# A change to a kernel

A Trainium2 kernel in Tile. Each change is traced through the code before it is run; then its result is given, and at the end why.

## The inputs

From the reference program:

~~~python
D_MODEL = 2048
BATCH = 1
SEQ = 256
DEPTH = 2
N_META = 16
MIX_WIDTH = D_MODEL
V_DIM = 128
QK_NOPE = 128
QK_ROPE = 64
QK_DIM = QK_NOPE + QK_ROPE
ATT_HEADS = (MIX_WIDTH // 2) // V_DIM
ATT_WIDTH = ATT_HEADS * V_DIM
Q_LORA = 512
KV_LORA = 256
HY_WIDTH = MIX_WIDTH - ATT_WIDTH
HY_ORDER = 2
SHORT_CONV = 3
FILT_EMB = 33
FILT_BANDS = (FILT_EMB - 1) // 2
FILT_ORDER = 64
DECAY_TARGET = 1e-2
FAST_DECAY_PCT = 0.3
SLOW_DECAY_PCT = 1.5
D_FF = -(-8 * D_MODEL // (3 * 256)) * 256
ROPE_THETA = 10000.0
Q_BLOCK = 128
EPS = 1e-6
IN_COLS = Q_LORA + KV_LORA + QK_ROPE + (HY_ORDER + 1) * HY_WIDTH
kernel_name = 'hybrid_mla_hyena_encoder'
_drawn_inputs = setup_inputs
def setup_inputs(seed: int = 0) -> dict:
    key = jax.random.key(seed)
    ks = jax.random.split(key, 32)
    def nrm(k, shape, scale):
        return jax.random.normal(k, shape, jnp.float32) * scale
    return {
        'x': nrm(ks[0], (BATCH, SEQ, D_MODEL), 1.0),
        'meta_tokens': nrm(ks[1], (N_META, D_MODEL), 1.0),
        'norm_mix_g': 1.0 + nrm(ks[2], (DEPTH, D_MODEL), 0.02),
        'w_in': nrm(ks[3], (DEPTH, D_MODEL, IN_COLS), D_MODEL ** -0.5),
        'q_lat_g': 1.0 + nrm(ks[4], (DEPTH, Q_LORA), 0.02),
        'kv_lat_g': 1.0 + nrm(ks[5], (DEPTH, KV_LORA), 0.02),
        'w_uq': nrm(ks[6], (DEPTH, Q_LORA, ATT_HEADS * QK_DIM), Q_LORA ** -0.5),
        'w_ukv': nrm(ks[7], (DEPTH, KV_LORA, ATT_HEADS * (QK_NOPE + V_DIM)), KV_LORA ** -0.5),
        'q_norm_g': 1.0 + nrm(ks[8], (DEPTH, QK_DIM), 0.02),
        'k_norm_g': 1.0 + nrm(ks[9], (DEPTH, QK_DIM), 0.02),
        'conv_w': nrm(ks[10], (DEPTH, SHORT_CONV, (HY_ORDER + 1) * HY_WIDTH), SHORT_CONV ** -0.5),
        'conv_b': nrm(ks[11], (DEPTH, (HY_ORDER + 1) * HY_WIDTH), 0.02),
        'filt_w1': nrm(ks[12], (DEPTH, FILT_EMB, FILT_ORDER), FILT_EMB ** -0.5),
        'filt_b1': nrm(ks[13], (DEPTH, FILT_ORDER), 0.1),
        'filt_freq1': 1.0 + nrm(ks[14], (DEPTH, FILT_ORDER), 0.1),
        'filt_w2': nrm(ks[15], (DEPTH, FILT_ORDER, FILT_ORDER), FILT_ORDER ** -0.5),
        'filt_b2': nrm(ks[16], (DEPTH, FILT_ORDER), 0.1),
        'filt_freq2': 1.0 + nrm(ks[17], (DEPTH, FILT_ORDER), 0.1),
        'filt_w3': nrm(ks[18], (DEPTH, FILT_ORDER, 2 * HY_WIDTH), FILT_ORDER ** -0.5),
        'hy_skip': nrm(ks[19], (DEPTH, HY_WIDTH), 1.0),
        'attn_out_g': 1.0 + nrm(ks[20], (DEPTH, ATT_WIDTH), 0.02),
        'hy_out_g': 1.0 + nrm(ks[21], (DEPTH, HY_WIDTH), 0.02),
        'w_out': nrm(ks[22], (DEPTH, MIX_WIDTH, D_MODEL), MIX_WIDTH ** -0.5),
        'norm_ffn_g': 1.0 + nrm(ks[23], (DEPTH, D_MODEL), 0.02),
        'w_gate': nrm(ks[24], (DEPTH, D_MODEL, D_FF), D_MODEL ** -0.5),
        'w_up': nrm(ks[25], (DEPTH, D_MODEL, D_FF), D_MODEL ** -0.5),
        'w_down': nrm(ks[26], (DEPTH, D_FF, D_MODEL), D_FF ** -0.5),
    }
def setup_inputs(seed=0):
    import zlib
    import numpy as np
    out = dict(_drawn_inputs(seed))
    spreads = {}
    factors = {'q_lat_g': 4.885,
     'q_norm_g': 5.168,
     'k_norm_g': 4.579,
     'attn_out_g': 3.438,
     'hy_out_g': 3.797,
     'norm_ffn_g': 3.564}
    for name, (base, spread) in spreads.items():
        noise = np.random.default_rng([zlib.crc32(name.encode()), seed]).standard_normal(out[name].shape)
        drawn = base * np.exp(spread * noise) if base else spread * noise
        out[name] = __import__('jax').numpy.asarray(drawn.astype(out[name].dtype))
    for name, factor in factors.items():
        out[name] = (out[name] * factor).astype(out[name].dtype)
    return out
~~~

## The kernel

This version passes the check below.

~~~python
import math
from contextlib import ExitStack
import concourse.bass as bass
import concourse.tile as tile
from concourse import mybir
from concourse.masks import make_identity
from concourse._compat import with_exitstack
F32 = mybir.dt.float32
F32R = mybir.dt.float32r
AF = mybir.ActivationFunctionType
ALU = mybir.AluOpType
AX = mybir.AxisListType
P = 128
T = 272
NM = 16
KT = 16
NL = 2
DFF_T = 44
FF_CHUNKS = ((0, 16), (16, 16), (32, 12))
HEADS = 8
EPS = 1e-6
SCALE = 192.0 ** -0.5
C_GM, C_GF, C_GQL, C_GKL = 0, 16, 32, 36
C_QN, C_QR, C_QRS, C_KN, C_KR, C_KRS = 38, 39, 40, 41, 42, 43
C_W0, C_W1, C_W2, C_CB = 44, 68, 92, 116
C_AG, C_HG = 140, 148
C_B1, C_F1, C_B2, C_F2 = 156, 157, 158, 159
C_T0 = 160
NP = 161
TS = 306
NR = 18
RAW_BUFS = 3
SPLIT_W = 512
SPLIT_BUFS = 6
HEAP = 112
GB = 3
CHAINS = ("dma", "hi", "lo")
PREP = 2
NEARLY = 2
QV = 3
SCHED = (
    dict(lat=1, nets=0, pair=(4, 4, 11, 11), tab=16, conv=(14, 15, 17, 18), gq=1, gp=2, gt=3, gl=1, gw=2, gm=1, gf=3, gk=2, gu=3, gy=2, uw=(1, 3), fe=1),
    dict(lat=0, nets=0, pair=(2, 6, 9, 11), tab=14, conv=(12, 17, 17, 22), gq=2, gp=2, gt=1, gl=1, gw=2, gm=1, gf=1, gk=2, gu=2, gy=2, uw=(1,), fe=1),
)
@with_exitstack
def tile_hybrid_encoder(ctx: ExitStack, tc: tile.TileContext, a: dict):
    nc = tc.nc
    PS = bass.MemoryType.PSUM
    cpool = ctx.enter_context(tc.tile_pool(name="cpool", bufs=1))
    heap = ctx.enter_context(tc.tile_pool(name="heap", bufs=HEAP))
    rawp = ctx.enter_context(tc.tile_pool(name="rawp", bufs=RAW_BUFS))
    hip = ctx.enter_context(tc.tile_pool(name="hip", bufs=SPLIT_BUFS))
    lop = ctx.enter_context(tc.tile_pool(name="lop", bufs=SPLIT_BUFS))
    smallp = ctx.enter_context(tc.tile_pool(name="smallp", bufs=24))
    remp = ctx.enter_context(tc.tile_pool(name="remp", bufs=4))
    psg = ctx.enter_context(tc.tile_pool(name="psg", bufs=GB, space=PS))
    psa = ctx.enter_context(tc.tile_pool(name="psa", bufs=8 - GB, space=PS))
    MM = nc.tensor.matmul
    TR = nc.tensor.transpose
    chains = {}
    def chain(key, bi):
        if key in CHAINS:
            if key in chains:
                tc.add_manual_dep(
                    bi.ins, chains[key],
                    mybir.DependencyInfo(mybir.DependencyClass.NoSync, mybir.DependencyReason.DATA),
                    reason="stream order")
            chains[key] = bi.ins.name
        return bi
    uid = [0]
    def nm(s):
        uid[0] += 1
        return f"{s}_{uid[0]}"
    def HT(name, dt=F32):
        return heap.tile([P, T], dt, tag="t1", name=nm(name))
    def SM(name):
        return smallp.tile([P, 1], F32, tag="s1", name=nm(name))
    def PG(name):
        return psg.tile([P, 512], F32, tag="g", name=nm(name))
    def PA(name):
        return psa.tile([P, 512], F32, tag="a", name=nm(name))
    ident = cpool.tile([P, P], F32, name="ident")
    make_identity(nc, ident)
    ones = cpool.tile([P, P], F32, name="ones")
    nc.gpsimd.memset(ones, 1.0)
    epsb = cpool.tile([P, 1], F32, name="epsb")
    nc.gpsimd.memset(epsb, EPS)
    par = cpool.tile([P, NL * NP], F32, name="par")
    nc.scalar.dma_start(out=par, in_=a["par"])
    cosT = cpool.tile([P, T], F32, name="cosT")
    sinT = cpool.tile([P, T], F32, name="sinT")
    def pc(l, c):
        return par[:, l * NP + c : l * NP + c + 1]
    hq = [cpool.tile([P, 4, T], F32, name=f"h{q}") for q in range(4)]
    h = [hq[m // 4][:, m % 4, :] for m in range(KT)]
    def split(hi, lo, src, g=None, chained=False, pool=False):
        if g is None:
            h_ = nc.scalar.copy(out=hi, in_=src)
            l_ = (nc.gpsimd if pool else nc.vector).tensor_tensor(
                out=lo, in0=src, in1=hi.bitcast(F32), op=ALU.subtract)
            if chained:
                chain("hi", h_)
                if not pool:
                    chain("lo", l_)
        else:
            nc.scalar.activation(hi, src, AF.Copy, scale=g)
            nc.vector.scalar_tensor_tensor(
                out=lo, in0=src, scalar=g, in1=hi.bitcast(F32), op0=ALU.mult, op1=ALU.subtract
            )
    def load(src, rows, width, name):
        t = HT(name)
        nc.sync.dma_start(out=t[:rows, :width], in_=src)
        return t
    def load_raw(src, ncols, name):
        raw = rawp.tile([P, 2048], F32, tag="raw", name=nm(name))
        chain("dma", nc.sync.dma_start(out=raw[:, :ncols], in_=src))
        return raw
    class Parts:
        def __init__(self, src, ncols, name, pool=()):
            self.tiles, self.name = [], name
            if src is None:
                return
            raw = load_raw(src, ncols, name)
            for c in range(0, ncols, SPLIT_W):
                self.more(raw, c, min(SPLIT_W, ncols - c), c // SPLIT_W in pool)
        def more(self, raw, c, w, pool=False):
            hi = hip.tile([P, SPLIT_W], F32R, tag="hi", name=nm(self.name + "h"))
            lo = lop.tile([P, SPLIT_W], F32R, tag="lo", name=nm(self.name + "l"))
            split(hi[:, :w], lo[:, :w], raw[:, c : c + w], chained=True, pool=pool)
            self.tiles.append((hi, lo))
        def at(self, c, n=P):
            hi, lo = self.tiles[c // SPLIT_W]
            o = c % SPLIT_W
            return hi[:, o : o + n], lo[:, o : o + n]
    def mm3(ps, lh, ll, rh, rl, first, last):
        MM(ps, lhsT=lh, rhs=rh, start=first, stop=False)
        MM(ps, lhsT=lh, rhs=rl, start=False, stop=False)
        MM(ps, lhsT=ll, rhs=rh, start=False, stop=last)
    def gemm_tile(ps, src, nk, xs, t0, name, pool=()):
        parts = Parts(src, nk * P, name, pool)
        for k in range(nk):
            wh, wl = parts.at(k * P)
            xh, xl = xs[k]
            mm3(ps[:, : T - t0], wh, wl, xh[:, t0:T], xl[:, t0:T], k == 0, k == nk - 1)
    def rstd(acc, n, t0, name, more=None):
        w = slice(t0, T)
        ps = PA(name + "s")
        MM(ps[:, : T - t0], lhsT=ones, rhs=acc[:, w], start=True, stop=more is None)
        if more is not None:
            MM(ps[:, : T - t0], lhsT=ones, rhs=more[:, w], start=False, stop=True)
        t = HT(name + "r")
        rsqrt(t, HT(name + "r0"), HT(name + "m"), ps[:, : T - t0], w, n)
        return t
    def rsqrt(t, r0, m, psw, w, n):
        nc.scalar.activation(t[:, w], psw, AF.Ln, bias=epsb[:, 0:1], scale=1.0 / n)
        nc.scalar.activation(r0[:, w], t[:, w], AF.Exp, scale=-0.5)
        nc.vector.tensor_scalar(out=m[:, w], in0=psw, scalar1=1.0 / n, scalar2=EPS,
                                op0=ALU.mult, op1=ALU.add)
        nc.scalar.activation(t[:, w], r0[:, w], AF.Square)
        nc.vector.scalar_tensor_tensor(out=t[:, w], in0=t[:, w], scalar=-0.5, in1=m[:, w],
                                       op0=ALU.mult, op1=ALU.mult)
        nc.vector.scalar_tensor_tensor(out=t[:, w], in0=t[:, w], scalar=1.5, in1=r0[:, w],
                                       op0=ALU.add, op1=ALU.mult)
    class Sum2:
        def __init__(self, name):
            self.acc = self.more = None
            self.name = name
        def add(self, src, t0=0, eng=None, pool_sq=False):
            w = slice(t0, T)
            sq = HT(self.name + "q")
            if pool_sq:
                nc.gpsimd.tensor_tensor(out=sq[:, w], in0=src, in1=src, op=ALU.mult)
            else:
                nc.scalar.activation(sq[:, w], src, AF.Square)
            if self.acc is None:
                self.acc = sq
            else:
                (eng or nc.gpsimd).tensor_tensor(out=self.acc[:, w], in0=self.acc[:, w], in1=sq[:, w], op=ALU.add)
    class Normed:
        def __init__(self, l, gcol, t0, name):
            self.l, self.gcol, self.t0, self.name = l, gcol, t0, name
            self.x = []
            self.sum = Sum2(name)
        def split(self, m):
            w = slice(self.t0, T)
            hi, lo = HT(self.name + "h", F32R), HT(self.name + "l", F32R)
            split(hi[:, w], lo[:, w], h[m][:, w], pc(self.l, self.gcol + m))
            self.x.append((hi, lo))
        def square(self, m):
            self.sum.add(h[m][:, self.t0 : T], self.t0)
        def add(self, m):
            self.split(m)
            self.square(m)
        def rstd(self):
            return rstd(self.sum.acc, 2048, self.t0, self.name, self.sum.more)
    TWO_PI = 2.0 * math.pi
    TP_HI = 6.28125
    TP_LO = TWO_PI - TP_HI
    MAGIC = 1.5 * 2.0 ** 23
    last_fn = [None]
    def ln_exp_tables():
        with tc.issue_after(last_fn[0].ins):
            nc.scalar.preload_act_table_set("natural_log_exp_and_others")
    fw = cpool.tile([64, NL * P], F32, name="fw")
    zT = cpool.tile([64, T], F32, name="zT")
    st = [[cpool.tile([P, TS], F32R, name=f"st{i}_{l}") for i in range(2)] for l in range(NL)]
    def sine(ps, l, cb, cf):
        x, k = HT("sx"), HT("sk")
        x, k = x[:64], k[:64]
        nc.vector.tensor_scalar(out=x, in0=ps, scalar1=pc(l, cb)[:64], scalar2=pc(l, cf)[:64],
                                op0=ALU.add, op1=ALU.mult)
        nc.vector.tensor_scalar(out=k, in0=x, scalar1=1.0 / TWO_PI, scalar2=MAGIC,
                                op0=ALU.mult, op1=ALU.add)
        nc.vector.tensor_scalar(out=k, in0=k, scalar1=MAGIC, scalar2=None, op0=ALU.subtract)
        nc.vector.scalar_tensor_tensor(out=x, in0=k, scalar=-TP_HI, in1=x, op0=ALU.mult, op1=ALU.add)
        nc.vector.scalar_tensor_tensor(out=x, in0=k, scalar=-TP_LO, in1=x, op0=ALU.mult, op1=ALU.add)
        nc.vector.tensor_scalar(out=x, in0=x, scalar1=3.1415925, scalar2=-3.1415925,
                                op0=ALU.min, op1=ALU.max)
        last_fn[0] = nc.scalar.activation(k, x, AF.Sin)
        return k
    def filter_nets():
        h1, h2 = [], []
        for l in range(NL):
            ps = PA("f1")
            MM(ps[:64, :T], lhsT=fw[:33, l * P : l * P + 64], rhs=zT[:33], start=True, stop=True)
            h1.append(sine(ps[:64, :T], l, C_B1, C_F1))
        yield
        for l in range(NL):
            ps = PA("f2")
            MM(ps[:64, :T], lhsT=fw[:64, l * P + 64 : (l + 1) * P], rhs=h1[l], start=True, stop=True)
            h2.append(sine(ps[:64, :T], l, C_B2, C_F2))
        ln_exp_tables()
        yield
        for l in range(NL):
            st1, st2 = st[l]
            nc.gpsimd.memset(st1.bitcast(F32), 0.0)
            nc.gpsimd.memset(st2.bitcast(F32), 0.0)
            for d, e, n in ((0, 0, 265), (265, 256, 9), (288, 265, 7), (297, 265, 7)):
                src, o = h2[l][:, e : e + n], slice(d, d + n)
                nc.scalar.copy(out=st1[:64, o], in_=src)
                nc.scalar.copy(out=st2[:64, o], in_=src)
                nc.vector.tensor_tensor(out=st1[64:, o], in0=src, in1=st1[:64, o].bitcast(F32), op=ALU.subtract)
        yield
    nx = Normed(0, C_GM, 0, "nm")
    pre = [PG("pre") for _ in range(3)]
    raws = [rawp.tile([P, 2048], F32, tag="raw", name=nm("first")) for _ in range(3)]
    for q in range(4):
        for m in ((0, 2), (2, 4)) if q == 0 else ((0, 4),):
            nc.sync.dma_start(out=hq[q][:, m[0] : m[1], :], in_=a["xT"][:, 4 * q + m[0] : 4 * q + m[1], :])
            if m[0] == 0:
                for b in range(3):
                    nc.sync.dma_start(out=raws[b][:, 512 * q : 512 * (q + 1)],
                                      in_=a["w_in"][0, b][:, 512 * q : 512 * (q + 1)])
    nc.scalar.preload_act_table_set("natural_log_exp_and_others")
    parts = [Parts(None, 0, "pre") for _ in range(3)]
    odd = Sum2("nm")
    for q in range(4):
        for m in range(4 * q, 4 * q + 4):
            nx.split(m)
        for b in range(3):
            parts[b].more(raws[b], 512 * q, 512, b == PREP)
        for m in range(4 * q, 4 * q + 4):
            if m % 2:
                odd.add(h[m], 0, nc.gpsimd, True)
            else:
                nx.sum.add(h[m], 0, nc.vector)
        for k in range(4 * q, 4 * q + 4):
            for b in range(3):
                wh, wl = parts[b].at(k * P)
                mm3(pre[b][:, :T], wh, wl, nx.x[k][0], nx.x[k][1], k == 0, k == KT - 1)
    nx.sum.more = odd.acc
    nc.scalar.dma_start(out=fw, in_=a["fw"])
    nc.scalar.dma_start(out=zT[:33], in_=a["zT"])
    nc.scalar.dma_start(out=cosT, in_=a["cosT"])
    nc.scalar.dma_start(out=sinT, in_=a["sinT"])
    CH = ((0, 128), (128, 240), (240, 272))
    def drive(fill, threads):
        live, todo = [], sorted(threads, key=lambda x: x[0])
        i = 0
        done = False
        while not done or live or todo:
            if not done:
                done = next(fill, "end") == "end"
            while todo and (todo[0][0] <= i or done):
                live.append(todo.pop(0)[1])
            live = [t for t in live if next(t, "end") != "end"]
            i += 1
    for l in range(NL):
        last = l == NL - 1
        sched = SCHED[l]
        def gap(key):
            for _ in range(sched[key]):
                yield
        q0 = NM if last else 0
        w = slice(q0, T)
        NT = T - q0
        qch = ((16, 144), (144, 272)) if last else ((16, 144), (144, 272), (0, 16))
        r1 = nx.rstd()
        xs = nx.x
        def w_in(b, t0, name):
            if l == 0 and b < 3:
                return pre[b]
            ps = (PA if l == 0 and b < 7 else PG)(name)
            gemm_tile(ps, a["w_in"][l, b], KT, xs, t0, name, sched["uw"] if name == "u" else ())
            return ps
        def latent(b0, n, t0, name, raws=None, s=None, pss=None):
            w = slice(t0, T)
            raws = [] if raws is None else raws
            s = s or Sum2(name)
            for i in range(n):
                ps = pss[i] if pss else w_in(b0 + i, t0, name)
                c = HT(name + "c")
                nc.vector.tensor_tensor(out=c[:, w], in0=ps[:, : T - t0], in1=r1[:, w], op=ALU.mult)
                s.add(c[:, w], t0)
                raws.append(c)
            return raws, s
        def latent_norm(raws, s, t0, gcol, width, name):
            w = slice(t0, T)
            r = rstd(s.acc, width, t0, name)
            out = []
            for i, c in enumerate(raws):
                nc.vector.scalar_tensor_tensor(out=c[:, w], in0=c[:, w], scalar=pc(l, gcol + i),
                                               in1=r[:, w], op0=ALU.mult, op1=ALU.mult)
                hi, lo = HT(name + "h", F32R), HT(name + "l", F32R)
                split(hi[:, w], lo[:, w], c[:, w])
                out.append((hi, lo))
            return out
        SW = ((0, 32), (32, 0), (64, 96), (96, 64))
        def rope_tables(cg, cgs):
            cg_, sg_ = HT("cg"), HT("sg")
            nc.gpsimd.tensor_scalar(out=cg_, in0=cosT, scalar1=pc(l, cg), scalar2=None, op0=ALU.mult)
            nc.gpsimd.tensor_scalar(out=sg_, in0=sinT, scalar1=pc(l, cgs), scalar2=None, op0=ALU.mult)
            return cg_, sg_
        def rope(src, tabs, t0):
            w = slice(t0, T)
            xsw, o = HT("rs"), HT("ro")
            for d, s in SW:
                nc.scalar.copy(out=xsw[d : d + 32, w], in_=src[s : s + 32])
            nc.vector.tensor_tensor(out=o[:, w], in0=src, in1=tabs[0][:, w], op=ALU.mult)
            nc.gpsimd.tensor_tensor(out=xsw[:, w], in0=xsw[:, w], in1=tabs[1][:, w], op=ALU.mult)
            nc.gpsimd.tensor_tensor(out=o[:, w], in0=o[:, w], in1=xsw[:, w], op=ALU.add)
            return o
        at = {}
        amix = [None] * HEADS
        sum_a = Sum2("sa")
        vs = [[None] * 4 for _ in CH]
        qps = [w_in(3 + i, q0, "ql") for i in range(NEARLY)] if l == 0 else []
        kvc, kvs = latent(0, 2, 0, "kv")
        kr = HT("kr")
        ps = w_in(2, 0, "kr")
        kvl = latent_norm(kvc, kvs, 0, C_GKL, 256, "kv")
        nc.vector.tensor_tensor(out=kr, in0=ps[:, :T], in1=r1, op=ALU.mult)
        qlc, qls = [], Sum2("ql")
        if qps:
            latent(3, NEARLY, q0, "ql", qlc, qls, qps)
        latent(3 + len(qps), QV - len(qps), q0, "ql", qlc, qls)
        parts = Parts(a["w_v"][l], 2048, "wv")
        for c, (c0, c1) in enumerate(CH):
            n = c1 - c0
            for half in range(2):
                ps = PA("v")
                for k in range(2):
                    wh, wl = parts.at(k * 1024 + half * 512, 512)
                    lh, ll = kvl[k][0][:, c0:c1], kvl[k][1][:, c0:c1]
                    MM(ps[:n], lhsT=lh, rhs=wh, start=k == 0, stop=False)
                    MM(ps[:n], lhsT=lh, rhs=wl, start=False, stop=False)
                    MM(ps[:n], lhsT=ll, rhs=wh, start=False, stop=k == 1)
                for j in range(2):
                    src = ps[:n, j * 256 : (j + 1) * 256]
                    hi = HT("vh", F32R)
                    nc.scalar.copy(out=hi[:n, :256], in_=src)
                    if c == 2:
                        nc.scalar.copy(out=hi[n : 2 * n, :256], in_=src)
                        lo = hi[2 * n : 3 * n]
                    else:
                        lo = HT("vl", F32R)
                    nc.vector.tensor_tensor(out=lo[:n, :256], in0=src, in1=hi[:n, :256].bitcast(F32), op=ALU.subtract)
                    vs[c][2 * half + j] = (hi, lo)
        latent(3 + QV, 4 - QV, q0, "ql", qlc, qls)
        def latents():
            at["qla"] = latent_norm(qlc, qls, q0, C_GQL, 512, "ql")
            ktab = rope_tables(C_KR, C_KRS)
            at["qtab"] = rope_tables(C_QR, C_QRS)
            krot = rope(kr, ktab, 0)
            khi, klo = HT("krh", F32R), HT("krl", F32R)
            split(khi, klo, krot)
            at["krot"] = (khi, klo)
            at["krsq"] = HT("krsq")
            nc.scalar.activation(at["krsq"], kr, AF.Square)
            yield
        def softmax(ps, n, rk, rq, name):
            mx, sm = SM("mx"), SM("sm")
            p = HT(name)
            nc.vector.tensor_tensor(out=p[:n], in0=ps[:n, :T], in1=rk[:n], op=ALU.mult)
            nc.vector.tensor_reduce(out=mx[:n], in_=p[:n], axis=AX.X, op=ALU.max)
            nc.vector.tensor_scalar(out=mx[:n], in0=mx[:n], scalar1=rq[1][:n], scalar2=None, op0=ALU.mult)
            nc.scalar.activation(p[:n], p[:n], AF.Exp, bias=mx[:n], scale=rq[0][:n], accum_out=sm[:n])
            nc.vector.reciprocal(out=sm[:n], in_=sm[:n])
            nc.vector.tensor_scalar(out=p[:n], in0=p[:n], scalar1=sm[:n], scalar2=None, op0=ALU.mult)
            return p
        def pair(pr):
            parts = Parts(a["w_qk"][l, pr], 2048, "wq")
            pst = []
            qla = at["qla"]
            for i in range(3):
                ps = PA("q")
                for k in range(4):
                    wh, wl = parts.at((i * 4 + k) * P)
                    mm3(ps[:, :NT], wh, wl, qla[k][0][:, w], qla[k][1][:, w], k == 0, k == 3)
                pst.append(ps[:, :NT])
            qrsq = HT("qrsq")
            def head_evict(ps, gcol, sqr, half, t0, name):
                w = slice(t0, T)
                hi, lo, sq = HT(name + "h", F32R), HT(name + "l", F32R), HT(name + "s")
                nc.scalar.activation(sq[:, w], ps, AF.Square)
                split(hi[:, w], lo[:, w], ps, pc(l, gcol))
                hs = slice(64 * half, 64 * half + 64)
                nc.gpsimd.tensor_tensor(out=sq[hs, w], in0=sq[hs, w], in1=sqr[hs, w], op=ALU.add)
                return hi, lo, sq
            nc.scalar.activation(qrsq[:, w], pst[2], AF.Square)
            qrot = rope(pst[2], at["qtab"], q0)
            qe = [head_evict(pst[j], C_QN, qrsq, j, q0, "qn") for j in range(2)]
            qr = []
            for j in range(2):
                hs = slice(64 * j, 64 * j + 64)
                oh = slice(64 - 64 * j, 128 - 64 * j)
                t = HT("qr", F32R)
                nc.scalar.copy(out=t[hs, w], in_=qrot[hs, w])
                nc.vector.tensor_tensor(out=t[oh, w], in0=qrot[hs, w], in1=t[hs, w].bitcast(F32), op=ALU.subtract)
                qr.append(t)
            ke = []
            for j in range(2):
                ps = PA("k")
                for k in range(2):
                    wh, wl = parts.at(1536 + (j * 2 + k) * P)
                    mm3(ps[:, :T], wh, wl, kvl[k][0], kvl[k][1], k == 0, k == 1)
                ke.append(head_evict(ps[:, :T], C_KN, at["krsq"], j, 0, "kn"))
            yield from gap("gq")
            nq = len(qch)
            rk = [rstd(ke[j][2], 192, 0, "kn") for j in range(2)]
            ps = PA("qn")
            for j in range(2):
                for c, (s0, s1) in enumerate(qch):
                    o = j * nq + c
                    s1 = max(s1, s0 + P)
                    MM(ps[:, o : o + 1], lhsT=qe[j][2][:, s0:s1], rhs=ones[:, :1], start=True, stop=True)
            rq, rqn = HT("rq"), HT("rqn")
            rsqrt(rq, HT("rqt"), HT("rqm"), ps[:, : 2 * nq], slice(0, 2 * nq), 192)
            nc.vector.tensor_scalar(out=rqn[:, : 2 * nq], in0=rq[:, : 2 * nq], scalar1=-SCALE, scalar2=None, op0=ALU.mult)
            nc.vector.tensor_scalar(out=rq[:, : 2 * nq], in0=rq[:, : 2 * nq], scalar1=SCALE, scalar2=None, op0=ALU.mult)
            yield from gap("gp")
            def scores(j):
                ps_ = []
                kh, kl = ke[j][:2]
                qh, ql = qe[j][:2]
                for c, (s0, s1) in enumerate(qch):
                    n = s1 - s0
                    o = j * nq + c
                    ps = PA("s")
                    pw = ps[:n, :T]
                    MM(pw, lhsT=qr[j][:, s0:s1], rhs=at["krot"][0], start=True, stop=False)
                    MM(pw, lhsT=qr[j][:, s0:s1], rhs=at["krot"][1], start=False, stop=False)
                    mm3(pw, qh[:, s0:s1], ql[:, s0:s1], kh, kl, False, True)
                    ps_.append(softmax(ps, n, rk[j], (rq[:, o : o + 1], rqn[:, o : o + 1]), "p"))
                return ps_
            def turn(p):
                pt = []
                for c, (c0, c1) in enumerate(CH):
                    n = c1 - c0
                    pp = PA("pt")
                    for (s0, s1), x in zip(qch, p):
                        TR(out=pp[:n, s0:s1], in_=x[: s1 - s0, c0:c1], identity=ident[: s1 - s0, : s1 - s0])
                    hi = HT("pth", F32R)
                    nc.scalar.copy(out=hi[:n, w], in_=pp[:n, w])
                    if c == 2:
                        nc.scalar.copy(out=hi[2 * n : 3 * n, w], in_=pp[:n, w])
                        lo = hi[n : 2 * n]
                    else:
                        lo = HT("ptl", F32R)
                    nc.vector.tensor_tensor(out=lo[:n, w], in0=pp[:n, w], in1=hi[:n, w].bitcast(F32), op=ALU.subtract)
                    pt.append((hi, lo))
                return pt
            def outp(j, pt):
                hd = 2 * pr + j
                po = PA("o")
                o = slice(j * P, (j + 1) * P)
                for c, (c0, c1) in enumerate(CH[:2]):
                    n = c1 - c0
                    mm3(po[:, :NT], vs[c][pr][0][:n, o], vs[c][pr][1][:n, o], pt[c][0][:n, w], pt[c][1][:n, w],
                        c == 0, False)
                MM(po[:, :NT], lhsT=vs[2][pr][0][:96, o], rhs=pt[2][0][:96, w], start=False, stop=True)
                hi, lo = HT("mh", F32R), HT("ml", F32R)
                sum_a.add(po[:, :NT], q0)
                split(hi[:, w], lo[:, w], po[:, :NT], pc(l, C_AG + hd))
                amix[hd] = (hi, lo)
            p0 = scores(0)
            yield
            t0_ = turn(p0)
            p1 = scores(1)
            yield
            outp(0, t0_)
            t1_ = turn(p1)
            yield
            outp(1, t1_)
            yield
        x0s = [None] * 8
        vvs = [None] * 8
        def stream_tile(j, b, t0):
            ps = w_in(b, t0, "u")
            w = slice(t0, T)
            u, c = HT("u"), HT("uc")
            nc.vector.tensor_tensor(out=u[:, w], in0=ps[:, : T - t0], in1=r1[:, w], op=ALU.mult)
            nc.scalar.activation(c[:, w], u[:, w], AF.Identity, scale=pc(l, C_W1 + j), bias=pc(l, C_CB + j))
            nc.vector.scalar_tensor_tensor(out=c[:, t0 + 1 : T], in0=u[:, t0 : T - 1], scalar=pc(l, C_W0 + j),
                                           in1=c[:, t0 + 1 : T], op0=ALU.mult, op1=ALU.add)
            nc.vector.scalar_tensor_tensor(out=c[:, t0 : T - 1], in0=u[:, t0 + 1 : T], scalar=pc(l, C_W2 + j),
                                           in1=c[:, t0 : T - 1], op0=ALU.mult, op1=ALU.add)
            return c
        def hyena_in():
            for i in range(8):
                x1 = stream_tile(8 + i, 7 + 2 * i, 0)
                yield
                v = stream_tile(16 + i, 8 + 2 * i, 0)
                nc.gpsimd.tensor_tensor(out=v, in0=v, in1=x1, op=ALU.mult)
                vvs[i] = v
                yield
            for i in range(8):
                x0s[i] = stream_tile(i, 23 + i, q0 - 2 if q0 else 0)
                yield
        sum_y = Sum2("sy")
        ymix = [None] * 8
        ft = {}
        def conv_tables():
            W = (256, 256, 256, 128)
            def loads(src, rows, widths, name):
                out, c = [], 0
                for wd in widths:
                    out.append((load(src[:rows, c : c + wd], rows, wd, name), wd))
                    c += wd
                return out
            def table(raws, name):
                out = []
                for raw, wd in raws:
                    hi, lo = HT(name + "h", F32R), HT(name + "l", F32R)
                    split(hi[:, :wd], lo[:, :wd], raw[:, :wd])
                    out.append((hi, lo))
                return out
            def rem_table(raws):
                out = []
                for raw, wd in raws:
                    t = HT("fr", F32R)
                    nc.scalar.copy(out=t[:96, :wd], in_=raw[:96, :wd])
                    nc.vector.tensor_tensor(out=t[64:96, :wd], in0=raw[64:96, :wd],
                                            in1=t[64:96, :wd].bitcast(F32), op=ALU.subtract)
                    out.append(t)
                return out
            r0 = loads(a["dft"], P, (256,) * 5, "ftw")
            yield from gap("gt")
            r1_ = loads(a["rdft"], 96, W, "frw")
            ft["main"] = table(r0, "ft")
            yield from gap("gt")
            r0 = loads(a["idft"], P, (T,) * 5, "itw")
            ft["rem"] = rem_table(r1_)
            yield from gap("gt")
            ft["inv"] = table(r0, "it")
            yield
        FT = {"R0": (((0, 0, 0),), (0, 0)), "R1": (((0, P, 1),), (0, P)),
              "I0": (((1, 0, 1),), (1, 0)), "I1": (((1, P, 0),), (1, P)),
              "PU": (((2, 0, 0), (2, P, 1)), (2, 0)),
              "PA": (((3, 0, 0), (3, P, 1)), (2, P)),
              "PB": (((4, 0, 0), (4, P, 1)), (3, 0))}
        def dft(ps, name, sig, first=True, last_=True):
            main, rem = sig
            blocks, (ri, ro) = FT[name]
            for x, (i, o, c) in enumerate(blocks):
                th, tl = ft["main"][i]
                sh, sl = main[c]
                mm3(ps, th[:, o : o + P], tl[:, o : o + P], sh[:, :256], sl[:, :256],
                    first and x == 0, False)
            MM(ps, lhsT=ft["rem"][ri][:96, ro : ro + P], rhs=rem[:96, :256], start=False, stop=last_)
        def rem_tile(name):
            t = HT(name, F32R)
            nc.gpsimd.memset(t.bitcast(F32)[:96, :256], 0.0)
            return t
        def rem_split(t, src, cs):
            nc.scalar.copy(out=t[0:NR, cs], in_=src)
            nc.scalar.copy(out=t[64 : 64 + NR, cs], in_=src)
            nc.vector.tensor_tensor(out=t[32 : 32 + NR, cs], in0=src, in1=t[0:NR, cs].bitcast(F32), op=ALU.subtract)
        def conv_group(g):
            st1, st2 = st[l]
            c0 = (g % 2) * 512
            wf, wb = (load(a["w3"][l, g // 2][:, c0 + d * 256 : c0 + (d + 1) * 256], P, 256, "w3") for d in range(2))
            dec = [load(a["dec"][g, c], P, 256, "dec") for c in range(2)]
            dec.append(load(a["dec"][g, 2][:50], 50, 256, "dec"))
            skip = load(a["skip"][l, g], NR, 256, "skip")
            yield from gap("gl")
            def parts_of(t, name):
                hi, lo = HT(name + "h", F32R), HT(name + "l", F32R)
                split(hi[:, :256], lo[:, :256], t[:, :256])
                return hi, lo
            w3 = []
            for op, x, y in ((ALU.add, wf, wb), (ALU.subtract, wb, wf)):
                t = HT("w3s")
                nc.gpsimd.tensor_tensor(out=t[:, :256], in0=x[:, :256], in1=y[:, :256], op=op)
                w3.append(t)
            yield from gap("gw")
            w3 = [parts_of(t, "w3") for t in w3]
            yield from gap("gm")
            def filt(c0, n):
                ps = PA("h")
                for x, (hi, lo) in enumerate(w3):
                    o = ps[:n, x * 256 : (x + 1) * 256]
                    MM(o, lhsT=st1[:, c0 : c0 + n], rhs=hi[:, :256], start=True, stop=False)
                    MM(o, lhsT=st2[:, c0 : c0 + n], rhs=lo[:, :256], start=False, stop=True)
                return ps
            fs = ([], [])
            for c in range(2):
                ps = filt(c * P, P)
                for x in range(2):
                    t = HT("fb")
                    nc.vector.tensor_tensor(out=t[:, :256], in0=ps[:, x * 256 : (x + 1) * 256],
                                            in1=dec[c][:, :256], op=ALU.mult)
                    fs[x].append(t)
            ps = filt(256, 50)
            q0_, q1_ = slice(0, NR), slice(32, 32 + NR)
            rs = []
            for x in range(2):
                t, u = HT("rt"), HT("ru")
                px = ps[:, x * 256 : (x + 1) * 256]
                nc.vector.tensor_tensor(out=t[q0_, :256], in0=px[q0_], in1=dec[2][q0_, :256], op=ALU.mult)
                if x == 0:
                    nc.vector.scalar_tensor_tensor(out=t[q0_, :256], in0=ps[q0_, 256:512], scalar=pc(l, C_T0)[q0_],
                                                   in1=t[q0_, :256], op0=ALU.mult, op1=ALU.add)
                    nc.gpsimd.tensor_tensor(out=t[q0_, :256], in0=t[q0_, :256], in1=skip[q0_, :256], op=ALU.add)
                nc.vector.tensor_tensor(out=u[q0_, :256], in0=px[q1_], in1=dec[2][q1_, :256], op=ALU.mult)
                nc.gpsimd.tensor_tensor(out=t[q0_, :256], in0=t[q0_, :256], in1=u[q0_, :256], op=ALU.add)
                rs.append(t)
            am, bm = [], []
            for lst, (d, r) in zip((am, bm), fs):
                for op in (ALU.add, ALU.subtract):
                    t = HT("av")
                    (nc.gpsimd if op == ALU.add else (nc.gpsimd if sched["fe"] else nc.vector)).tensor_tensor(out=t[:, :256], in0=d[:, :256], in1=r[:, :256], op=op)
                    lst.append(t)
            yield from gap("gf")
            am, bm = ([parts_of(t, "k") for t in x] for x in (am, bm))
            arem, brem = rem_tile("ar"), rem_tile("br")
            rem_split(arem, rs[0][q0_, :256], slice(0, 256))
            rem_split(brem, rs[1][q0_, :256], slice(0, 256))
            folded = []
            for i in range(2):
                vv = vvs[2 * g + i]
                f, r = HT("vf"), remp.tile([P, NR], F32, tag="r1", name=nm("vr"))
                for x, op in enumerate((ALU.add, ALU.subtract)):
                    nc.gpsimd.tensor_tensor(out=f[:, x * P : (x + 1) * P], in0=vv[:, 1 : P + 1],
                                            in1=vv[:, T - 1 : 143 : -1], op=op)
                    nc.gpsimd.tensor_tensor(out=r[:, 9 * x : 9 * x + 7], in0=vv[:, 129:136],
                                            in1=vv[:, 143:136:-1], op=op)
                    nc.gpsimd.tensor_copy(out=r[:, 9 * x + 7 : 9 * x + 9], in_=vv[:, 136::-136])
                folded.append((f, r))
            yield from gap("gk")
            A, B = (am, arem), (bm, brem)
            ker = {}
            for names in (("R0", "I0"), ("R1", "I1"), ("P",)):
                ps = PA("K" + names[0])
                for x, name in enumerate(names):
                    o = ps[:, x * 256 : (x + 1) * 256]
                    if name == "P":
                        dft(o, "PA", A, True, False)
                        dft(o, "PB", B, False, True)
                    else:
                        dft(o, name, B if x else A)
                for x, name in enumerate(names):
                    t = HT("K" + name)
                    nc.scalar.copy(out=t[:, :256], in_=ps[:, x * 256 : (x + 1) * 256])
                    ker[name] = t
            um = [(HT("uh", F32R), HT("ul", F32R)) for _ in range(2)]
            urem = rem_tile("ur")
            for i in range(2):
                f, r = folded[i]
                pp = PA("vt")
                for c in range(2):
                    TR(out=pp[:, c * P : (c + 1) * P], in_=f[:, c * P : (c + 1) * P], identity=ident)
                TR(out=pp[:NR, 2 * P : 3 * P], in_=r, identity=ident)
                cs = slice(i * P, (i + 1) * P)
                sg = [(um[c][0][:, cs], um[c][1][:, cs], pp[:, c * P : (c + 1) * P]) for c in range(2)]
                sg.append((urem[0:NR, cs], urem[32 : 32 + NR, cs], pp[:NR, 2 * P : 3 * P]))
                for hi, lo, src in sg:
                    nc.scalar.copy(out=hi, in_=src)
                nc.scalar.copy(out=urem[64 : 64 + NR, cs], in_=sg[2][2])
                for hi, lo, src in sg:
                    nc.vector.tensor_tensor(out=lo, in0=src, in1=hi.bitcast(F32), op=ALU.subtract)
            U = (um, urem)
            yield from gap("gu")
            ys = []
            def ysplit(y):
                hi, lo = HT("yh", F32R), HT("yl", F32R)
                split(hi[:, :256], lo[:, :256], y[:, :256])
                ys.append((hi, lo))
            for j in range(2):
                pu = PA("Ur")
                pr_, pi_ = pu[:, :256], pu[:, 256:]
                dft(pr_, f"R{j}", U)
                dft(pi_, f"I{j}", U)
                kre, kim = ker[f"R{j}"], ker[f"I{j}"]
                t = [HT("yp") for _ in range(4)]
                for tt, u_, k_ in ((t[0], pr_, kre), (t[1], pi_, kim), (t[2], pi_, kre), (t[3], pr_, kim)):
                    nc.vector.tensor_tensor(out=tt[:, :256], in0=u_[:, :256], in1=k_[:, :256], op=ALU.mult)
                nc.gpsimd.tensor_tensor(out=t[0][:, :256], in0=t[0][:, :256], in1=t[1][:, :256], op=ALU.add)
                nc.gpsimd.tensor_tensor(out=t[2][:, :256], in0=t[2][:, :256], in1=t[3][:, :256], op=ALU.subtract)
                ysplit(t[0])
                ysplit(t[2])
            pu = PA("Up")
            dft(pu[:, :256], "PU", U)
            t = HT("yp")
            nc.vector.tensor_tensor(out=t[:, :256], in0=pu[:, :256], in1=ker["P"][:, :256], op=ALU.mult)
            ysplit(t)
            yield from gap("gy")
            for i in range(2):
                m = 2 * g + i
                cs = slice(i * P, (i + 1) * P)
                po = PA("cv")
                for s in range(5):
                    it = ft["inv"][s]
                    mm3(po[:, :NT], ys[s][0][:, cs], ys[s][1][:, cs], it[0][:, w], it[1][:, w], s == 0, s == 4)
                y = HT("y")
                nc.vector.tensor_tensor(out=y[:, w], in0=po[:, :NT], in1=x0s[m][:, w], op=ALU.mult)
                sum_y.add(y[:, w], q0)
                hi, lo = HT("mh", F32R), HT("ml", F32R)
                split(hi[:, w], lo[:, w], y[:, w], pc(l, C_HG + m))
                ymix[m] = (hi, lo)
            yield
        def add_res(m, ps, r):
            psw = ps[:, :NT]
            nc.vector.tensor_tensor(out=psw, in0=psw, in1=r[:, w], op=ALU.mult)
            nc.vector.tensor_tensor(out=h[m][:, w], in0=h[m][:, w], in1=psw, op=ALU.add)
        def fill():
            yield from hyena_in()
            r_a = rstd(sum_a.acc, 1024, q0, "ra")
            for m in range(KT):
                ps = PG("wo")
                gemm_tile(ps, a["w_out"][l, 0, m], 8, amix, q0, "wo")
                add_res(m, ps, r_a)
                yield
        threads = [(sched["lat"], latents())] + [(t0, pair(p)) for p, t0 in enumerate(sched["pair"])]
        if not last:
            threads.append((sched["nets"], filter_nets()))
        threads.append((sched["tab"], conv_tables()))
        threads += [(t0, conv_group(g)) for g, t0 in enumerate(sched["conv"])]
        drive(fill(), threads)
        r_y = rstd(sum_y.acc, 1024, q0, "ry")
        nf = Normed(l, C_GF, q0, "nf")
        for m in range(KT):
            ps = (PA if m % 2 else PG)("wo")
            gemm_tile(ps, a["w_out"][l, 1, m], 8, ymix, q0, "wo")
            add_res(m, ps, r_y)
            nf.add(m)
        r2 = nf.rstd()
        xf = nf.x
        acts = {}
        def gate_up(c):
            f0, fn = FF_CHUNKS[c]
            for f in range(f0, f0 + fn):
                pg = PG("fg")
                gemm_tile(pg, a["w_gate"][l, f], KT, xf, q0, "wg")
                pu = PG("fu")
                gemm_tile(pu, a["w_up"][l, f], KT, xf, q0, "wu")
                t, u = HT("gt"), HT("up")
                nc.vector.tensor_tensor(out=t[:, w], in0=pg[:, :NT], in1=r2[:, w], op=ALU.mult)
                last_fn[0] = nc.scalar.activation(t[:, w], t[:, w], AF.Silu)
                nc.vector.tensor_tensor(out=u[:, w], in0=pu[:, :NT], in1=r2[:, w], op=ALU.mult)
                nc.gpsimd.tensor_tensor(out=t[:, w], in0=t[:, w], in1=u[:, w], op=ALU.mult)
                hi, lo = HT("ah", F32R), HT("al", F32R)
                split(hi[:, w], lo[:, w], t[:, w])
                acts[f] = (hi, lo)
        nx = None if last else Normed(l + 1, C_GM, 0, "nm")
        def down(c, final):
            f0, fn = FF_CHUNKS[c]
            for m in range(KT):
                ps = PG("fd")
                gemm_tile(ps, a["w_down"][l, m][:, f0 * P : (f0 + fn) * P], fn,
                          [acts[f] for f in range(f0, f0 + fn)], q0, "wd")
                nc.vector.tensor_tensor(out=h[m][:, w], in0=h[m][:, w], in1=ps[:, :NT], op=ALU.add)
                if final:
                    if last:
                        nc.sync.dma_start(out=a["out"][m], in_=h[m][:, w])
                    else:
                        nx.add(m)
        nch = len(FF_CHUNKS)
        gate_up(0)
        for c in range(1, nch):
            gate_up(c)
            down(c - 1, False)
        if not last:
            ln_exp_tables()
        down(nch - 1, True)
def host_layout(inp):
    import numpy as np
    f = np.float32
    g = {k: np.asarray(v) for k, v in inp.items()}
    o = {}
    h0 = np.concatenate([g["meta_tokens"], g["x"][0]], axis=0)
    o["xT"] = np.ascontiguousarray(h0.T.reshape(KT, P, T).transpose(1, 0, 2))
    def blocks(w, nk):
        k, m = w.shape
        return np.ascontiguousarray(
            w.reshape(nk, P, m // P, P).transpose(2, 1, 0, 3).reshape(m // P, P, nk * P))
    hy = 832
    cols = [np.arange(512, 640), np.arange(640, 768), np.tile(np.arange(768, 832), 2)]
    cols += [np.arange(i * P, (i + 1) * P) for i in range(4)]
    for i in range(8):
        cols.append(hy + 1024 + i * P + np.arange(P))
        cols.append(hy + 2048 + i * P + np.arange(P))
    for i in range(8):
        cols.append(hy + i * P + np.arange(P))
    cols = np.concatenate(cols)
    o["w_in"] = np.stack([blocks(g["w_in"][l][:, cols], KT) for l in range(NL)])
    wq, wv = [], []
    for l in range(NL):
        prs = []
        kv = g["w_ukv"][l].reshape(256, HEADS, 256)
        for pr in range(4):
            h0_, h1_ = 2 * pr * 192, (2 * pr + 1) * 192
            c = np.concatenate([h0_ + np.arange(128), h1_ + np.arange(128),
                                h0_ + 128 + np.arange(64), h1_ + 128 + np.arange(64)])
            b = blocks(g["w_uq"][l][:, c], 4)
            kb = blocks(np.ascontiguousarray(kv[:, 2 * pr : 2 * pr + 2, :128]).reshape(256, 256), 2)
            prs.append(np.concatenate([b.transpose(1, 0, 2).reshape(P, 1536),
                                       kb.transpose(1, 0, 2).reshape(P, 512)], axis=1))
        wq.append(np.stack(prs))
        v = np.ascontiguousarray(kv[:, :, 128:]).reshape(2, P, 1024)
        wv.append(v.transpose(1, 0, 2).reshape(P, 2048))
    o["w_qk"], o["w_v"] = (np.ascontiguousarray(np.stack(x)) for x in (wq, wv))
    o["w_out"] = np.stack([np.stack([blocks(g["w_out"][l][:1024], 8), blocks(g["w_out"][l][1024:], 8)])
                           for l in range(NL)])
    o["w_gate"] = np.stack([blocks(g["w_gate"][l], KT) for l in range(NL)])
    o["w_up"] = np.stack([blocks(g["w_up"][l], KT) for l in range(NL)])
    o["w_down"] = np.stack([blocks(g["w_down"][l], DFF_T) for l in range(NL)])
    par = np.zeros((P, NL, NP), f)
    fw = np.zeros((64, NL, P), f)
    w3 = np.zeros((NL, 2, P, 1024), f)
    for l in range(NL):
        q = par[:, l]
        def put(c, v):
            v = v.reshape(-1, P).T
            q[:, c : c + v.shape[1]] = v
        def dup(v):
            return np.tile(v, 2)
        put(C_GM, g["norm_mix_g"][l])
        put(C_GF, g["norm_ffn_g"][l])
        put(C_GQL, g["q_lat_g"][l])
        put(C_GKL, g["kv_lat_g"][l])
        for nme, cn, cr, cs in (("q_norm_g", C_QN, C_QR, C_QRS), ("k_norm_g", C_KN, C_KR, C_KRS)):
            v = g[nme][l]
            put(cn, v[:128])
            put(cr, dup(v[128:]))
            put(cs, dup(np.roll(v[128:], 32)))
        for i, c in enumerate((C_W0, C_W1, C_W2)):
            put(c, g["conv_w"][l, i])
        put(C_CB, g["conv_b"][l])
        put(C_AG, g["attn_out_g"][l])
        put(C_HG, g["hy_out_g"][l])
        put(C_B1, dup(g["filt_b1"][l]))
        put(C_F1, dup(g["filt_freq1"][l]))
        put(C_B2, dup(g["filt_b2"][l]))
        put(C_F2, dup(g["filt_freq2"][l]))
        fw[:33, l, :64] = g["filt_w1"][l]
        fw[:, l, 64:] = g["filt_w2"][l]
        w = g["filt_w3"][l].reshape(64, 2, 4, 256).transpose(2, 0, 1, 3).reshape(2, 2, 64, 512)
        w = w.transpose(0, 2, 1, 3).reshape(2, 64, 1024)
        w3[l, :, :64] = w
        w3[l, :, 64:] = w
        q[[8, 17], C_T0] = -0.5
    o["par"] = par.reshape(P, NL * NP)
    o["fw"] = fw.reshape(64, NL * P)
    o["w3"] = w3
    skip = np.zeros((NL, 4, NR, 256), f)
    skip[:, :, 8] = skip[:, :, 17] = g["hy_skip"].reshape(NL, 4, 256)
    o["skip"] = skip
    pos = np.arange(T, dtype=f)
    inv = (f(10000.0) ** (-np.arange(0, 64, 2, dtype=f) / f(64))).astype(f)
    ang = pos[:, None] * inv[None, :]
    ang = np.concatenate([ang, ang], axis=1)
    sgn = np.concatenate([-np.ones(32, f), np.ones(32, f)])
    o["cosT"] = np.ascontiguousarray(np.tile(np.cos(ang).T, (2, 1))).astype(f)
    o["sinT"] = np.ascontiguousarray(np.tile((np.sin(ang) * sgn).T, (2, 1))).astype(f)
    t = np.linspace(0.0, 1.0, T, dtype=f)[:, None]
    wpos = (f(2.0 * math.pi) * np.arange(T, dtype=f) / f(T)).astype(f)
    freqs = np.linspace(1e-4, 15, 16, dtype=f)
    za = wpos[:, None] * freqs[None, :]
    up, rem, back = np.arange(1, 129), np.r_[129:137, 0], np.arange(143, 136, -1)
    down = T - up
    z = np.concatenate([t, np.cos(za), -np.sin(za)], axis=1).T
    o["zT"] = np.ascontiguousarray(z[:, np.r_[up, down, rem, back]]).astype(f)
    deltas = np.abs(np.linspace(math.log(1e-2) / 1.5, math.log(1e-2) / 0.3, 1024, dtype=f))
    decay = np.exp(-t * deltas[None, :]).astype(f)
    dec = np.zeros((3, P, 1024), f)
    dec[0], dec[1] = decay[up], decay[down]
    dec[2, 0:9] = dec[2, 9:18] = decay[rem]
    dec[2, [8, 17]] *= f(0.5)
    dec[2, 32:39], dec[2, 41:48] = decay[back], -decay[back]
    o["dec"] = np.ascontiguousarray(dec.reshape(3, P, 4, 256).transpose(2, 0, 1, 3))
    n = 2 * T
    tt = np.arange(T)[:, None]
    fr = np.arange(T + 1)[None, :]
    an = 2 * np.pi * ((tt * fr) % n) / n
    C, S = np.cos(an), np.sin(an)
    S[:, 0] = 0.0
    S[:, T] = 0.0
    ev, od = np.arange(0, 256, 2), np.arange(1, 256, 2)
    even = np.arange(256, T + 1) % 2 == 0
    def blocks_of(rows):
        c, s_ = C[rows], S[rows]
        z = np.zeros((len(rows), P))
        top = [[c[:, ev], z], [z, c[:, od]], [z, s_[:, ev]], [s_[:, od], z]]
        c, s_ = c[:, 256:], s_[:, 256:]
        for lay in ("RIIR", "RR  ", "  II"):
            pair = []
            for d in range(2):
                b = np.zeros((len(rows), P))
                for x, kind in enumerate(lay):
                    if kind == "R":
                        b[:, 32 * x : 32 * x + 17] = c * (even if d == 0 else ~even)
                    elif kind == "I":
                        b[:, 32 * x : 32 * x + 17] = s_ * (~even if d == 0 else even)
                pair.append(b)
            top.append(pair)
        return top
    m = blocks_of(up)
    o["dft"] = np.concatenate([m[0][0], m[1][1], m[2][1], m[3][0]] + [x for p in m[4:] for x in p],
                              axis=1).astype(f)
    m = blocks_of(rem)
    rd = np.zeros((P, 7 * P), f)
    for x, (bs, bd) in enumerate(m):
        bd[7] = 0.0
        for off in (0, 32, 64):
            rd[off : off + 9, x * P : (x + 1) * P] = bs
            rd[off + 9 : off + 18, x * P : (x + 1) * P] = bd
    o["rdft"] = rd
    cf = np.full(T + 1, 2.0)
    cf[0] = cf[T] = 1.0
    WC = (C * cf / n).T
    WS = (S * cf / n).T
    idft = np.zeros((P, 5, T), f)
    for j, fs in enumerate((ev, od)):
        idft[:, 2 * j] = WC[fs]
        idft[:, 2 * j + 1] = WS[fs]
    for off, src in ((0, WC), (32, WS), (64, WC), (96, -WS)):
        idft[off : off + 17, 4] = src[256:]
    o["idft"] = idft.reshape(P, 5 * T)
    return o
def kernel(**inputs):
    import numpy as _np
    import concourse.bacc as _bacc
    import concourse.tile as _tile
    from concourse import mybir as _mybir
    from concourse.bass_utils import run_bass_kernel_spmd as _run
    arrays = host_layout(inputs)
    nc = _bacc.Bacc("TRN2", target_bir_lowering=False, num_devices=1)
    aps = {}
    for name, arr in arrays.items():
        aps[name] = nc.dram_tensor(name, arr.shape, _mybir.dt.from_np(arr.dtype), kind="ExternalInput").ap()
    aps["out"] = nc.dram_tensor("out", (KT, P, 256), _mybir.dt.float32, kind="ExternalOutput").ap()
    with _tile.TileContext(nc, schedule_with_timeline_sim=True) as tc:
        tile_hybrid_encoder(tc, aps)
    r = _run(nc, [arrays], core_ids=[0])
    y = _np.asarray(r.results[0]["out"])
    return _np.ascontiguousarray(y.reshape(2048, 256).T)[None]
~~~

## The check

Each version is built for the chip and then run in the instruction-level simulator with its race detector on. The run must end, and the outputs must be finite and agree with the reference within bounds. A version can fail by a data race, a semaphore race, a deadlock, NaN or inf, wrong values, a read of memory that it has not written, or a refusal by the build. The simulator fills memory that was never written with NaN and refuses most reads of bytes that still belong to an earlier tile. Tile gives a tile its slot at its first write; tiles of one tag take their slots in the order in which the code first writes them, while other ready work may be reordered; a deadlock over slots is found when the kernel is built. The race detector takes semaphore waits and drains, with what follows from them, as order. Queue order serves between TensorE's matmuls and transposes, except in the row-tile case below; on another engine it does not order a compute instruction's write after an earlier compute instruction's read, whatever the distance. It also counts as data races, when nothing orders them, two engines on one PSUM bank and 32-partition quadrant, reads included; two matmuls from different row tiles of one tiling mode into one bank and quadrant; and two Pool instructions in which different Q7 cores both read or both write the same 16 partitions, the cores being counted from each operand's start partition. A wait on an engine's compute instruction covers its earlier compute instructions. Most reads of SBUF or PSUM bytes last written under another tensor's name are refused, padding included.

## Change 1, to the kernel above

~~~diff
--- before.py
+++ after.py
@@ -16,7 +16,7 @@
 KT = 16
 NL = 2
 DFF_T = 44
-FF_CHUNKS = ((0, 16), (16, 16), (32, 12))
+FF_CHUNKS = ((0, 11), (11, 11), (22, 11), (33, 11))
 HEADS = 8
 EPS = 1e-6
 SCALE = 192.0 ** -0.5
@@ -30,17 +30,17 @@
 TS = 306
 NR = 18
 RAW_BUFS = 3
-SPLIT_W = 512
+SPLIT_W = 1024
 SPLIT_BUFS = 6
-HEAP = 112
+HEAP = 98
 GB = 3
 CHAINS = ("dma", "hi", "lo")
 PREP = 2
 NEARLY = 2
 QV = 3
 SCHED = (
-    dict(lat=1, nets=0, pair=(4, 4, 11, 11), tab=16, conv=(14, 15, 17, 18), gq=1, gp=2, gt=3, gl=1, gw=2, gm=1, gf=3, gk=2, gu=3, gy=2, uw=(1, 3), fe=1),
-    dict(lat=0, nets=0, pair=(2, 6, 9, 11), tab=14, conv=(12, 17, 17, 22), gq=2, gp=2, gt=1, gl=1, gw=2, gm=1, gf=1, gk=2, gu=2, gy=2, uw=(1,), fe=1),
+    dict(lat=1, nets=0, pair=(4, 4, 11, 11), tab=16, conv=(14, 15, 17, 18), gq=1, gp=2, gt=3, gl=1, gw=2, gm=1, gf=3, gk=2, gu=3, gy=2, uw=(1,), fe=1),
+    dict(lat=0, nets=0, pair=(2, 6, 9, 11), tab=14, conv=(12, 17, 17, 22), gq=2, gp=2, gt=1, gl=1, gw=2, gm=1, gf=1, gk=2, gu=2, gy=2, uw=(), fe=1),
 )
 @with_exitstack
 def tile_hybrid_encoder(ctx: ExitStack, tc: tile.TileContext, a: dict):
@@ -124,10 +124,13 @@
             for c in range(0, ncols, SPLIT_W):
                 self.more(raw, c, min(SPLIT_W, ncols - c), c // SPLIT_W in pool)
         def more(self, raw, c, w, pool=False):
-            hi = hip.tile([P, SPLIT_W], F32R, tag="hi", name=nm(self.name + "h"))
-            lo = lop.tile([P, SPLIT_W], F32R, tag="lo", name=nm(self.name + "l"))
-            split(hi[:, :w], lo[:, :w], raw[:, c : c + w], chained=True, pool=pool)
-            self.tiles.append((hi, lo))
+            o = c % SPLIT_W
+            if o == 0:
+                hi = hip.tile([P, SPLIT_W], F32R, tag="hi", name=nm(self.name + "h"))
+                lo = lop.tile([P, SPLIT_W], F32R, tag="lo", name=nm(self.name + "l"))
+                self.tiles.append((hi, lo))
+            hi, lo = self.tiles[-1]
+            split(hi[:, o : o + w], lo[:, o : o + w], raw[:, c : c + w], chained=True, pool=pool)
         def at(self, c, n=P):
             hi, lo = self.tiles[c // SPLIT_W]
             o = c % SPLIT_W
~~~

### Trace

1. The hunks, in order:
   - `FF_CHUNKS` becomes four chunks of 11. It touches `acts`, the `w_down` slices and the number of `down` passes.
   - `SPLIT_W` goes 512 to 1024, so the "hi" and "lo" tiles double, with `SPLIT_BUFS` still 6.
   - `HEAP` goes 112 to 98 slots of tag "t1".
   - `uw` becomes `(1,)` and `()`, choosing which column block has its low part on Pool.
   - `Parts.more` allocates only at `o == 0` and otherwise fills the second half of the last tile.

2. FF chunks. 0..10, 11..21, 22..32 and 33..43 cover all 44. In `down`, the slice is `f0 * P : (f0 + fn) * P`, 1408 columns, and the last one ends at 5632 = 44*128. The raw tile holds 2048. Each `acts[f]` is written by `gate_up(c)` before `down(c)`. This closes.

3. Indexing in `Parts`. For 1408 columns the loop gives c=0, w=1024 and c=1024, w=384. With k=10, `at(1280)` gives tile 1, columns 256..384, all written. For `w_v`, `at(k*1024+half*512, 512)` gives tile k, offset 0 or 512. For `w_qk`, 1536+384=1920 gives tile 1, offset 896..1024. `w_out` has one tile. No unwritten column is read.

4. The prologue calls `more(raws[b], 512*q, 512, ...)`. At q=0, o=0 and a tile is allocated per b. At q=1, o=512 fills the second half. At q=2, o=0 gives new tiles; q=3 fills them. That makes 6 tiles for 6 slots. Matmuls of q=0 read columns 0..511 while q=1 writes 512..1023, which are disjoint bytes. This closes.

5. `uw`: `c // SPLIT_W in pool` with c in {0, 1024} gives indices 0 and 1, so `(1,)` puts the second half on Pool. The operands are SBUF raw, hi and lo, legal for Pool.

6. Space, in bytes per partition.
   - cpool: ident 512, ones 512, epsb 32, par 1312, cosT and sinT 2176, hq 17408, fw 1024, zT 1088, st 4*1248=4992. Sum 29056.
   - heap 98*1088=106624; rawp 24576; hip and lop 2*6*4096=49152; smallp 768; remp 384.
   - Total 210560. The Trainium skill's SBUF page gives about 208 KiB usable. It fits by about 2,300.

7. Does the heap still hold what is live with 98 slots? In the FF phase: `xf` 32, `r2` 1, two chunks of acts 44, so 77 plus a few temporaries. That fits.

8. Mix phase of layer 0, after `latents()`: `xs` 32 (read until fill step 23), `r1` 1, `kvl` 4, `vs` 8+8+4=20, `qla` 8, `qtab` 2, `krot` 2, `krsq` 1. Sum 70. Fill step 4 leaves `vvs[0]`, `vvs[1]` and an x1: 73. `filter_nets` has ended.

9. `pair=(4, 4, 11, 11)` starts two pairs at i=4. Each first segment ends at `gap("gq")` with qe 2*3, qr 2, ke 2*3: 14 live. By code order this is 73+14+14=101, above 98. Old code had 112.

10. Could later work release slots? The `sq` tiles are last read by matmuls of `rstd` and "qn", which need a PA slot but no heap slot. Pair 1 reaches 98 after its first ke triple. Its second "k" bank is held, leaving 4 of 5 PA slots. Pair 0's two "kns" and "qn" matmuls can run and release 4 `sq` tiles: 94, and pair 1's last triple makes 97. So 101 alone is not yet a stop.

11. Next heap writes are fill step 5's `u` and `c`. Two PA slots remain, so pair 1's two "kns" matmuls release 2: 95, then 97 with u and c. After the step, u and x1 are gone: 73+10+12=95.
    - Pair 0's `rsqrt` calls reach 98 and fall back. Each finished one frees a PA slot, so pair 1's "qn" runs too.
    - After rk (2), rq and rqn: pair 0 holds 14, pair 1 holds 10, total 97.

12. Pair 1's first `rstd` needs t, r0 and m together: 97+3=100. `t` takes slot 98; `r0` has none. What could free one?
    - Pair 1's two "kns" banks and "qn" hold 3 PA slots, waiting for `rsqrt`.
    - Pair 0's `scores(0)` needs 3 "s" banks before qr, qe and ke lose their last reader; only 2 are free, and each filled bank waits for a softmax tile `p` from the heap.
    - Fill steps 6 on need `u` from the heap, and `xs` is kept to step 23.
    Nothing releases a slot.

13. Check against 112. At i=11 the first two pairs have ended and released `vs` of pr 0 and 1 (10 tiles). The live set is 33+27+6 `vvs`+8 `amix`+1 `sum_a.acc`=75; two pairs add 28: 103. That is within 112, so the count agrees with the passing code, and is again above 98. Even after early release of all the `sq` tiles that 5 PA banks permit, it stands at 97 when fill step 12 wants u and c, two more, with all 5 banks held.

14. Weighing. Indexing, space and chunks close. The heap cut leaves the mix phase of layer 0 short at i=4..5 and again at i=11..12, with tiles of one tag served in code order. The forecast is a slot cycle found when the kernel is built. The remaining doubt is the thin margin of two slots in step 12.

Verdict before the run: it deadlocks (chance of passing: 17 in 100).

### Result

The version deadlocked.

~~~text
DeadlockException: Deadlock detected!
Tile s_332_1801 (needed by I-1802, InstMatmult from kernel.py::464) is waiting for a slot of tag 'a' of pool 'psa' (bufs=5); all of that tag's slots are held by kns_295_1599, kns_299_1610, qn_303_1621, s_324_1771, s_328_1786.
Tile knr0_297_1602 (needed by I-1605, InstActivation from kernel.py::159) is waiting for a slot of tag 't1' of pool 'heap' (bufs=98); all of that tag's slots are held by cg_189_1033, knh_240_1363, knh_244_1377, knh_267_1471, knh_271_1485, knl_241_1364, knl_245_1378, knl_268_1472, knl_272_1486, knr_283_1560, knr_287_1571, knr_296_1601, krh_193_1046, krl_194_1047, krsq_195_1050, kvh_92_575, kvh_94_580, kvl_93_576, kvl_95_581, nmh_11_137, nmh_13_141, nmh_25_203, nmh_27_207, nmh_29_211, nmh_31_215, nmh_37_273, nmh_39_277, nmh_41_281, nmh_43_285, nmh_55_349, nmh_57_353, nmh_59_357, nmh_61_361, nmh_ [cut]
Tile u_396_2064 (needed by I-2075, InstMatmult from kernel.py::139) is waiting for a slot of tag 'g' of pool 'psg' (bufs=3); all of that tag's slots are held by u_308_1640, u_316_1705, u_348_1861.
Tile wqh_453_2370 (needed by I-2372, InstTensorCopy from kernel.py::98) is waiting for a slot of tag 'hi' of pool 'hip' (bufs=6); all of that tag's slots are held by uh_398_2067, uh_400_2071, uh_430_2210, uh_432_2214, uh_446_2305, uh_448_2309.
Tile u_541_2732 (needed by I-2733, InstDMACopy from kernel.py::116) is waiting for a slot of tag 'raw' of pool 'rawp' (bufs=3); all of that tag's slots are held by u_507_2585, wq_452_2368, wq_479_2476.
If the tiles on a line above must be live at the same time, raise bufs= for their tag or give some of them another tag.
  line 966, in kernel: with _tile.TileContext(nc, schedule_with_timeline_sim=True) as tc:
~~~

## Trying a fix

Steps 9 to 12 found it. The heap's 98 slots leave knr0_297_1602, pair 1's `r0`, waiting, while kns_295, kns_299, qn_303, s_324 and s_328 hold all 5 psa slots. `HEAP = 98` needs 112 again; its 15232 bytes come from `SPLIT_BUFS`, doubled in size by the change.

~~~diff
--- before.py
+++ after.py
@@ -32,6 +32,6 @@
 RAW_BUFS = 3
 SPLIT_W = 1024
-SPLIT_BUFS = 6
-HEAP = 98
+SPLIT_BUFS = 4
+HEAP = 112
 GB = 3
 CHAINS = ("dma", "hi", "lo")
~~~

The mix phase allocates as before at 112 slots, above the counted 101 and 103. Space is 29056 + 121856 + 24576 + 32768 + 1152 = 209408 bytes, below about 208 KiB. Four split slots hold 4096 columns against 3072 originally. In the prologue the third-quarter tiles of two blocks must wait for second-quarter matmuls, which stand earlier in the code, so no cycle follows. The residual risk is a changed interleaving, or a fault the early stop hid. Chance of passing: 88 in 100.

The patched version passed the check.

The run confirms that both lines together pass the check, though the patched version was not run on a chip. It cures the slot shortage and adds no order by hand. Given up are the `HEAP` cut and two split slots per pool, so the second and third blocks' third-quarter splits in the prologue wait for earlier matmuls. With six split slots, 112 heap slots would need 225792 bytes. The run shows that 112 heap slots are enough; it does not show that the kernel needs all 112, as the text before the run says.

## Why change 1 failed

By the check's text, tiles of one tag are first written in code order. A slot frees only after its tile's last use. A cycle can arise when a helper needs several heap slots at once while its PSUM bank stays held, and the other threads need that bank or a heap slot before they can free one. The original kernel was protected here by its 112 slots.

On a chip. The build stops while the instructions are being ordered, so no program exists and nothing reaches a chip.

The trace in hindsight. The forecast of a deadlock was right, and step 12 decided it: 97 held, one slot left, and a helper that needs three. The result settles step 14's doubt about the thin margin of two slots. The second shortage, at i=11 in step 13, was not reached by the failing build, which stopped on the first. The patched version keeps that same pair schedule with 112 slots, above the 103 counted there, and passes.

To carry over. When a change cuts the slots of a shared tag, count the live tiles where two scheduled threads overlap, add the temporaries of the next helper in code order, and check whether the PSUM banks it holds block every thread that could free a slot.
